# A change to a kernel

A Trainium2 kernel in raw Bass. Each change is traced through the code before it is run; then its result is given, and at the end why.

## The inputs

From the reference program:

~~~python
D_MODEL = 1024
BATCH = 1
SEQ = 1024
DEPTH = 2
PLE_DIM = 256
N_HEADS_DIFF = 4
DIFF_HEAD_DIM = 128
DIFF_HALF = DIFF_HEAD_DIM // 2
N_HEADS_FOX = 4
FOX_HEAD_DIM = 128
DIFF_W = N_HEADS_DIFF * DIFF_HEAD_DIM
FOX_W = N_HEADS_FOX * FOX_HEAD_DIM
MIX_W_EVEN = DIFF_W + FOX_W
EVEN_IN = 3 * DIFF_W + 3 * FOX_W + N_HEADS_FOX
Q_BLOCK = 128
GLA_HEADS = 4
GLA_DK = (D_MODEL // 2) // GLA_HEADS
GLA_DV = D_MODEL // GLA_HEADS
GLA_LOWRANK = 16
GLA_GATE_NORM = 16.0
GLA_CHUNK = 64
MIX_W_ODD = GLA_HEADS * GLA_DV
ODD_IN = 2 * GLA_HEADS * GLA_DK + 2 * GLA_HEADS * GLA_DV + GLA_LOWRANK
D_FF = 4 * D_MODEL
EPS = 1e-6
N_EVEN = (DEPTH + 1) // 2
N_ODD = DEPTH // 2
kernel_name = "hybrid_diff_fox_gla_trunk"
_drawn_inputs = setup_inputs
def setup_inputs(seed: int = 0) -> dict:
    key = jax.random.key(seed)
    ks = jax.random.split(key, 32)
    def nrm(k, shape, scale):
        return jax.random.normal(k, shape, jnp.float32) * scale
    def gain(k, shape):
        return 1.0 + 0.02 * jax.random.normal(k, shape, jnp.float32)
    return {
        "x": nrm(ks[0], (BATCH, SEQ, D_MODEL), 1.0),
        "p": nrm(ks[1], (DEPTH, BATCH, SEQ, PLE_DIM), 1.0),
        "norm_mix": gain(ks[2], (DEPTH, D_MODEL)),
        "norm_mlp": gain(ks[3], (DEPTH, D_MODEL)),
        "norm_ple": gain(ks[4], (DEPTH, D_MODEL)),
        "norm_final": gain(ks[5], (D_MODEL,)),
        "even_w_in": nrm(ks[6], (N_EVEN, D_MODEL, EVEN_IN), D_MODEL ** -0.5),
        "even_b_f": jax.random.uniform(ks[7], (N_EVEN, N_HEADS_FOX), jnp.float32, 1.0, 4.0),
        "lam_q1": nrm(ks[8], (N_EVEN, DIFF_HALF), 0.1),
        "lam_k1": nrm(ks[9], (N_EVEN, DIFF_HALF), 0.1),
        "lam_q2": nrm(ks[10], (N_EVEN, DIFF_HALF), 0.1),
        "lam_k2": nrm(ks[11], (N_EVEN, DIFF_HALF), 0.1),
        "diff_subln": gain(ks[12], (N_EVEN, DIFF_HEAD_DIM)),
        "even_w_o": nrm(ks[13], (N_EVEN, MIX_W_EVEN, D_MODEL), MIX_W_EVEN ** -0.5),
        "odd_w_in": nrm(ks[14], (N_ODD, D_MODEL, ODD_IN), D_MODEL ** -0.5),
        "odd_w_gk": nrm(ks[15], (N_ODD, GLA_LOWRANK, GLA_HEADS * GLA_DK), GLA_LOWRANK ** -0.5),
        "odd_b_gk": nrm(ks[16], (N_ODD, GLA_HEADS * GLA_DK), 0.1),
        "gla_onorm": gain(ks[17], (N_ODD, GLA_DV)),
        "odd_w_o": nrm(ks[18], (N_ODD, MIX_W_ODD, D_MODEL), MIX_W_ODD ** -0.5),
        "w_up": nrm(ks[19], (DEPTH, D_MODEL, D_FF), D_MODEL ** -0.5),
        "w_down": nrm(ks[20], (DEPTH, D_FF, D_MODEL), D_FF ** -0.5),
        "w_ple_gate": nrm(ks[21], (DEPTH, D_MODEL, D_MODEL), D_MODEL ** -0.5),
        "w_ple_proj": nrm(ks[22], (DEPTH, PLE_DIM, D_MODEL), PLE_DIM ** -0.5),
    }
def setup_inputs(seed=0):
    import zlib
    import numpy as np
    out = dict(_drawn_inputs(seed))
    spreads = {}
    factors = {'norm_ple': 49.634,
     'norm_final': 7.282,
     'lam_k1': 8.0,
     'lam_q2': 8.0,
     'diff_subln': 5.114,
     'odd_b_gk': 3.101,
     'gla_onorm': 30.901,
     'norm_mlp': 2.786}
    for name, (base, spread) in spreads.items():
        noise = np.random.default_rng([zlib.crc32(name.encode()), seed]).standard_normal(out[name].shape)
        drawn = base * np.exp(spread * noise) if base else spread * noise
        out[name] = __import__('jax').numpy.asarray(drawn.astype(out[name].dtype))
    for name, factor in factors.items():
        out[name] = (out[name] * factor).astype(out[name].dtype)
    return out
~~~

## The kernel

This version passes the check below. Parts that the changes do not touch are left out, as marked.

~~~python
from contextlib import ExitStack
import concourse.bass as bass
from concourse import mybir
from concourse.alu_op_type import AluOpType as ALU
F32 = mybir.dt.float32
F32R = mybir.dt.float32r
I32 = mybir.dt.int32
ACT = mybir.ActivationFunctionType
AX = mybir.AxisListType.X
ds = bass.ds
P = 128
D = 1024
SEQ = 1024
KT = D // P
HALF = SEQ // 2
NQT = SEQ // P
FF = 4 * D
CHUNKS = FF // HALF
UPS = HALF // P
FOLDED = CHUNKS - 1
PAIRS = KT // 2
BLOCKS = 7
# ... lines 23 to 63 left out
class Idx:
    def __init__(self, c, terms=()):
        self.c, self.terms = c, tuple(terms)
    def __add__(self, n):
        if isinstance(n, Idx):
            return Idx(self.c + n.c, self.terms + n.terms)
        return Idx(self.c + n, self.terms)
    def times(self, m):
        return Idx(self.c * m, [(k * m, r) for k, r in self.terms])
    def half(self):
        return Idx(self.c // 2, [(k // 2, r) for k, r in self.terms])
    @property
    def parity(self):
        assert all(k % 2 == 0 for k, _ in self.terms)
        return self.c % 2
    def at(self, add=0):
        v = self.c + add
        for k, r in self.terms:
            v = r * k + v
        return v
    def cols(self, n, scale=None, add=0):
        s = self.times(n if scale is None else scale)
        return ds(s.at(add), n)
# ... lines 87 to 115 left out
PLAN = [plan_layer(0), plan_layer(1)]
FOLD = [("A11", "B11", "A", True), ("S1", "T1", "D", True), ("A12", "B21", "A", False), ("S2", "T2", "B", True),
        ("S3", "T3", "E", True), ("S4", "B22", "D", False), ("A22", "T4", "E", True)]
W_BLOCK = [f[0] for f in FOLD]
X_BLOCK = [f[1] for f in FOLD]
A_RAW = {"A11": 0, "A12": 1, "A21": 2, "A22": 3}
S_RAW = {"S1": 0, "S2": 1, "S3": 2, "S4": 3}
# ... lines 123 to 125 left out
def folded_chunk(layer, c):
    return layer * FOLDED + c
def hid_base(layer, c):
    return layer * (2 * BLOCKS * FOLDED + 2 * UPS) + 2 * BLOCKS * c
def build_trunk(nc, x_t, p_t, panels, pairs, gains, b_f, lam_vec, g_sub, w_gk, b_gk, g_on, out_t):
    m_dram = nc.dram_tensor("level_masks", [P, 8 * P], F32, kind="Internal").ap()
    h_dram = nc.dram_tensor("h_spill", [KT, P, SEQ], F32, kind="Internal").ap()
    ctx = ExitStack()
    with ctx:
# ... lines 135 to 168 left out
        b_hi, b_lo, o_raw, pt_hi, pt_lo = m["b_hi"], m["b_lo"], m["o_raw"], m["pt_hi"], m["pt_lo"]
# ... lines 170 to 183 left out
        wraw = sb("wraw", [P, 2, KT, P])
# ... lines 185 to 192 left out
        zt, zs, cm, q1_rest = m["zt"], m["zs"], m["cm"], m["q1_rest"]
# ... lines 194 to 221 left out
        w_loaded = [sem("w_loaded0"), sem("w_loaded1")]
        w_hi_ready, w_lo_ready = sem("w_hi_ready"), sem("w_lo_ready")
        unit_ready, unit_free = sem("unit_ready"), sem("unit_free")
        x_hi_ready, x_lo_ready = sem("x_hi_ready"), sem("x_lo_ready")
        sq_ready, sq_added = sem("sq_ready"), sem("sq_added")
# ... lines 227 to 250 left out
        w_sums_ready, blk_hi_ready, blk_lo_ready = sem("w_sums_ready"), sem("blk_hi_ready"), sem("blk_lo_ready")
        fold_done, m1_ready, fold_read, fold_added = (sem("fold_done"), sem("m1_ready"), sem("fold_read"),
# ... lines 253 to 268 left out
            return hd.times(NQT) + (DIFF_HEADS * NQT + i)
        def second_halves(a, lv):
            hb = 64 >> lv
            return a.rearrange("p (b n) -> p b n", n=2 * hb)[:, :, hb:2 * hb]
        def state_c(c):
            return state[:, c % 2]
# ... lines 275 to 284 stand in the diff
        def _(sp):
            def load_panel(p):
                if not (isinstance(p.at(), int) and p.at() < 2):
                    sp.wait_ge(w_lo_ready, p.at(-1))
                sp.dma_start(wraw[:, p.parity].rearrange("p k m -> p (k m)"),
                             panels[p.cols(1)].rearrange("a p n -> p (a n)")).then_inc(w_loaded[p.parity], 16)
            def load_panels(first, count):
                if count % 2:
                    load_panel(Idx(first))
                    first, count = first + 1, count - 1
                with sp.Fori(0, count // 2) as i:
                    for s in range(2):
                        load_panel(Idx(first + s, [(2, i)]))
            for layer, st in enumerate(PLAN):
                if layer == 0:
                    load_panel(Idx(0))
                    sp.dma_start(h[:, 0], x_t[0]).then_inc(x_loaded[0], 16)
                    load_panel(Idx(1))
                    for o in range(2, KT, 2):
                        sp.dma_start(h[:, o], x_t[o]).then_inc(x_loaded[o], 16)
# ... lines 305 to 307 left out
                def wo_and_residual(o, first):
                    if first and layer == 1:
                        sp.wait_ge(gla_o, GLA_HEADS * NQT)
                        sp.wait_ge(h_spilled, 16 * KT)
                        residual(o, first)
                    for s in range(2):
                        load_panel(o + (st["wo"] + s))
                    if first and layer == 0:
                        sp.wait_ge(o_evacuated, 4 * HEADS + 1)
                    if not (first and layer == 1):
                        residual(o, first)
                def residual(o, first):
                    src = x_t if layer == 0 else h_dram
                    for s in range(2):
                        if not (first and layer == 0):
                            sp.wait_ge(h_loaded[s], (o.half() + 4 * layer).times(16).at())
                        sp.dma_start(h[:, (o + s).cols(1)].rearrange("p a n -> p (a n)"),
                                     src[(o + s).cols(1)].rearrange("a p n -> p (a n)")).then_inc(h_loaded[s], 16)
# ... lines 326 to 348 stand in the diff
                    if o < KT - FINAL_GP:
                        sp.wait_ge(final_ready, (KT - FINAL_GP) * half + o + 2)
                    else:
                        sp.wait_ge(final_gp, FINAL_GP * half + o - (KT - FINAL_GP) + 2)
                    sp.dma_start(out_t[o:o + 2, :, half_cols(half)].rearrange("a p n -> p a n"),
                                 h[:, o:o + 2, half_cols(half)]).then_inc(out_stored, 16)
            sp.wait_ge(out_stored, 16 * KT)
        @block.tensor
        def _(pe):
# ... lines 358 to 366 left out
            def unit(p, half, hi, lo, x_base=None, k_order=range(KT), places=range(KT), half_major=False):
                s, u = p.parity, p.times(2) + half
                if 0 in places:
                    if half == 0:
                        pe.wait_ge(w_lo_ready, p.at(1))
# ... lines 372 to 379 left out
                if KT - 1 in places:
                    last.then_inc(unit_ready, 1)
            def panel(p, hi, lo, x_base=None, norm=None, k_order=range(KT), begun=0, half_major=False):
                for half in range(2):
                    unit(p, half, hi, lo, x_base, k_order, range(begun, KT), half_major)
                    if norm is not None and half == 0:
                        norm_sums(norm)
# ... lines 387 to 394 left out
            def stage(p, count, hi, lo, x_base=None, norm=None, k_order=range(KT), begun=0, half_major=False):
                if x_base is not None:
                    for s in range(2):
                        first = s == 0
# ... lines 399 to 557 left out
            def rest_of_layer(layer):
# ... lines 559 to 561 left out
                def folded_pair(c, q):
                    pair = PAIRS * folded_chunk(layer, c) + q
                    read = 6 * (pair - 1)
                    for j, (_, _, bank, start) in enumerate(FOLD):
                        pe.wait_ge(blk_lo_ready, BLOCKS * pair + j + 1)
                        if j == 0 and pair:
                            pe.wait_ge(fold_read, read + 2)
                        if j == 1 and pair:
                            pe.wait_ge(fold_read, read + 5)
                        if j == 2:
                            pe.wait_ge(m1_ready, pair + 1)
                        if j == 4 and pair:
                            pe.wait_ge(fold_read, read + 6)
                        if j == 5:
                            pe.wait_ge(fold_read, read + 6 + 1)
                        if j == 6:
                            pe.wait_ge(fold_read, read + 6 + 4)
                        for kk in range(2):
                            if q == 0 and (j == 0 or kk == 1):
                                pe.wait_ge(hid_lo_ready, hid_base(layer, c) + BLOCKS * kk + j + 1)
                            last = product(BANK[bank], blk(whi, layer, j)[:, kk], blk(wlo, layer, j)[:, kk],
                                           hid_hi[:, j, kk], hid_lo[:, j, kk], start and kk == 0, kk == 1)
                        last.then_inc(fold_done, 1)
                def plain_pair(q):
                    n, first = st["down"] + q, PAIRS * layer + q
                    pe.wait_ge(w_lo_ready, n + 1)
                    for i in range(2):
                        for half in range(2):
                            if i == 0 and q:
                                pe.wait_ge(first_free, 2 * (first - 1) + half + 1)
                            if i == 1:
                                pe.wait_ge(unit_free, 2 * n + half - 1)
                            out = gemm_ps[:, half] if i else to_ps[:, half_cols(half)]
                            for o in range(UPS):
                                kk, r = o // 2, o % 2
                                if q == 0 and i == 0:
                                    pe.wait_ge(hid_lo_ready, hid_base(layer, FOLDED) + 2 * o + half + 1)
                                x, k = X_RAW[LOAN[r, half]], 2 * (2 * i + r) + kk
# ... lines 600 to 615 stand in the diff
                    s = p % 2
                    pe.wait_ge(w_lo_ready, p + 1)
                    if j == 0:
                        pe.wait_ge(p_lo_ready, layer + 1)
                    half = j // 2
                    wh = whi[:, s].rearrange("p k m -> p (k m)")
                    wl = wlo[:, s].rearrange("p k m -> p (k m)")
                    for e in range(2):
                        if j:
                            pe.wait_ge(unit_free, 2 * p + e - 1)
                        elif e == 1:
                            pe.wait_ge(norm_ms, 2 * (st["norm"] + 3))
# ... lines 628 to 633 left out
                        last.then_inc(unit_ready, 1)
                panel(Idx(st["gate"] + 5), b_hi, b_lo)
                stage(Idx(st["gate"] + 6), KT - 2, b_hi, b_lo)
            st = PLAN[0]
            pe.wait_ge(const_ready, 1)
            for k in range(KT):
                if k == KT - 1:
                    norm_sums(st["norm"])
                for p in range(2):
                    if k == 0:
                        pe.wait_ge(w_lo_ready, p + 1)
                    for half in range(2):
# ... lines 646 to 649 left out
                        if k == KT - 1:
                            last.then_inc(unit_ready, 1)
            pe.wait_ge(ph_ready, 1)
            for n, out in enumerate((s_ps[:, 1], gemm_ps[:].rearrange("p h n -> p (h n)"))):
                p = st["heads"] + 1 + n
                pe.wait_ge(w_lo_ready, p + 1)
                if n:
                    pe.wait_ge(unit_free, 2)
                for half in range(2):
# ... lines 659 to 661 left out
                    last.then_inc(unit_ready, 1)
# ... lines 663 to 682 left out
        def _(gp):
# ... lines 684 to 702 left out
            def add_squares(n, o, half):
                a = o.times(2) + (16 * n + half)
                gp.wait_ge(sq_ready, a.at(1))
                return a
            def tile_squares(n, o, first):
                for half in range(2):
                    a = add_squares(n, o, half)
                    if first:
                        if n >= 1:
                            gp.wait_ge(norm_sum, 2 * n)
                        nc.gpsimd.tensor_copy(sumsq[:, half], zs[:, half]).then_inc(sq_added, 1)
# ... lines 714 to 741 left out
            for layer, st in enumerate(PLAN):
# ... lines 743 to 751 left out
                def w_sum(c, q, name):
                    pair = PAIRS * folded_chunk(layer, c) + q
                    k = S_RAW[name]
                    if name == "S1":
                        gp.wait_ge(pair_loaded[q % 2], 16 * (2 * folded_chunk(layer, c) + q // 2 + 1))
                    if pair:
                        gp.wait_ge(blk_lo_ready, BLOCKS * (pair - 1) + W_BLOCK.index(name) + 1)
                    a11, a12, a21, a22 = (raw_blk(layer, q, n) for n in ("A11", "A12", "A21", "A22"))
                    if name in ("S2", "S4"):
                        gp.wait_ge(w_sums_ready, 4 * pair + k)
                    in0, in1, op = {"S1": (a21, a22, ALU.add), "S2": (w_sums[:, 0], a11, ALU.subtract),
                                    "S3": (a11, a21, ALU.subtract), "S4": (a12, w_sums[:, 1], ALU.subtract)}[name]
                    nc.gpsimd.tensor_tensor(w_sums[:, k], in0, in1, op).then_inc(w_sums_ready, 1)
                def x_sum(c, kk, which):
                    done = 8 * folded_chunk(layer, c) + 4 * kk
                    raw = 2 * UPS * (CHUNKS * layer + c) + 4 * kk
                    b11, b12, b21, b22 = (hid_raw[:, X_RAW[n], kk] for n in ("B11", "B12", "B21", "B22"))
                    t1, v = hid_raw[:, X_RAW["T1"], kk], hid_raw[:, X_RAW["T4"], kk]
# ... lines 770 to 776 left out
                def fold_add(c, q, o, half, u, read):
                    gp.wait_ge(fold_read, 6 * (PAIRS * folded_chunk(layer, c) + q) + read)
                    out = h[:, 2 * q + o, half_cols(half)]
                    nc.gpsimd.tensor_tensor(out, out, u, ALU.add).then_inc(fold_added, 1)
                for c in range(FOLDED):
                    x_sum(c, 0, SUMS_T1)
                    x_sum(c, 0, SUMS_V)
                    x_sum(c, 0, SUMS_T3)
                    x_sum(c, 0, SUMS_T4)
                    for name in S_RAW:
                        w_sum(c, 0, name)
                    x_sum(c, 1, SUMS_T1)
                    x_sum(c, 1, SUMS_V)
                    w_sum(c, 1, "S1")
                    w_sum(c, 1, "S2")
                    x_sum(c, 1, SUMS_T3)
                    x_sum(c, 1, SUMS_T4)
                    w_sum(c, 1, "S3")
                    w_sum(c, 1, "S4")
                    for q in range(PAIRS):
                        if 1 <= q < PAIRS - 1:
                            w_sum(c, q + 1, "S1")
                        if q:
                            fold_add(c, q - 1, 1, 0, u3[:], 6)
                        if 1 <= q < PAIRS - 1:
                            for name in ("S2", "S3", "S4"):
                                w_sum(c, q + 1, name)
                        fold_add(c, q, 1, 1, u3[:], 4)
                        fold_add(c, q, 0, 1, u2, 5)
                    fold_add(c, PAIRS - 1, 1, 0, u3[:], 6)
                all_squares(st["norm"] + 2)
                gp.wait_ge(unit_ready, 2 * st["gate"])
# ... lines 809 to 813 left out
                all_squares(st["norm"] + 3, spill if layer == 0 else None)
# ... lines 815 to 822 left out
        def _(act):
# ... lines 824 to 826 left out
            def w_hi(p):
                if p.at() is not None and isinstance(p.at(), int) and p.at() >= PANELS:
                    return
                act.wait_ge(w_loaded[p.parity], p.half().times(16).at(16))
                if not (isinstance(p.at(), int) and p.at() < 2):
                    act.wait_ge(unit_ready, p.times(2).at(-2))
                A(whi[:, p.parity], wraw[:, p.parity], ACT.Copy).then_inc(w_hi_ready, 1)
            def finish(n, o, half, next_hi):
                a = o.times(2) + (16 * n + half)
# ... lines 836 to 845 stand in the diff
                for half in range(2):
                    act.wait_ge(norm_sum, 2 * n + half + 1)
                    r = rstd[:, half_cols(half)]
                    A(r, s_ps[:, 0, half_cols(half)], ACT.Ln, scale=1.0 / D, bias=eps).then_inc(norm_ms, 1)
                    act.wait_ge(norm_ms, 2 * n + half + 1)
                    A(r, r, ACT.Exp, scale=-0.5).then_inc(norm_root, 1)
            def taker(share, first, work):
                taken = [0]
                def take(point):
                    for u in range(taken[0], share.complete(point)):
                        work(first + u // 2, u)
# ... lines 857 to 877 left out
            def attention(hd, diff, share, following, next_diff):
# ... lines 879 to 884 left out
                def exps(i, mp):
                    n = (i + 1) * P
                    act.wait_ge(negmax_ready, task(hd, i, mp, diff).at(1))
                    pair = mp if diff else i % 2
# ... lines 889 to 895 left out
                if not diff:
                    A(v_t[:], o_raw[:, hd.cols(1, scale=1, add=-SUB_LAG)].rearrange("p a n -> p (a n)"),
                      ACT.Square).then_inc(sub_sq, 1)
                if last_head:
                    act.wait_ge(unit_ready, 2 * PLAN[0]["wo"])
# ... lines 901 to 948 left out
            def output_gate(p, halves=(0, 1)):
                for half in halves:
                    act.wait_ge(unit_free, p.times(2).at(half + 1))
                    A(zs[:, half], zt[:, half], ACT.Sigmoid).then_inc(sig_ready, 1)
                ln_exp_tables()
            def gla_head(hd, share, first, following):
# ... lines 955 to 979 left out
                for t, dst in enumerate((dec, lev)):
                    last = A(dst[:], o_raw1[:, (hd.times(2) + t).cols(1)].rearrange("p a n -> p (a n)"), ACT.Square)
# ... lines 982 to 994 left out
            def rest_of_layer(layer):
                st = PLAN[layer]
                def wo(o):
                    for half in range(2):
                        act.wait_ge(unit_free, (o + st["wo"]).times(2).at(half + 1))
                        finish(st["norm"] + 1, o, half, b_hi)
                    w_hi(o + (st["wo"] + 2))
                pairs(KT, wo)
# ... lines 1003 to 1008 stand in the diff
                        A(hid_hi[:, x, kk], zt[:, half], ACT.Square).then_inc(hid_hi_ready, 1)
                    A(hid_raw[:, X_RAW[name], kk], zt[:, half], ACT.Square).then_inc(raw_ready, 1)
                def block_hi(c, kk, name):
                    done = 8 * folded_chunk(layer, c) + 4 * kk
                    if name == "T1":
                        act.wait_ge(x_sums_ready, done + SUMS_T1)
                    if name == "T2":
                        act.wait_ge(t2_ready, 2 * folded_chunk(layer, c) + kk + 1)
                    if name == "T3":
                        act.wait_ge(x_sums_ready, done + SUMS_T3)
                    if name == "B22":
                        act.wait_ge(raw_ready, 2 * UPS * (CHUNKS * layer + c) + 4 * kk + 4)
                    if name == "T4":
                        act.wait_ge(x_sums_ready, done + SUMS_T4)
                    A(hid_hi[:, X_BLOCK.index(name), kk], hid_raw[:, X_RAW[name], kk],
                      ACT.Copy).then_inc(hid_hi_ready, 1)
                def w_blk_hi(c, q, j):
                    pair, name = PAIRS * folded_chunk(layer, c) + q, W_BLOCK[j]
                    if name == "A11":
                        act.wait_ge(pair_loaded[q % 2], 16 * (2 * folded_chunk(layer, c) + q // 2 + 1))
                    if name in S_RAW:
                        act.wait_ge(w_sums_ready, 4 * pair + S_RAW[name] + 1)
# ... lines 1031 to 1037 stand in the diff
                    pair = PAIRS * folded_chunk(layer, c) + q
                    act.wait_ge(fold_done, BLOCKS * pair + 1)
                    if pair:
# ... lines 1041 to 1054 stand in the diff
                    w_hi(Idx(n + 3))
                    for name in ("T2", "T3", "B22", "T4"):
# ... lines 1057 to 1087 stand in the diff
                            if i == 0:
                                act.wait_ge(first_free, 2 * (PAIRS * layer + q) + half + 1)
                            else:
                                act.wait_ge(unit_free, 2 * (st["down"] + q) + half + 1)
                            finish(st["norm"] + 2, Idx(2 * q + i), half, b_hi)
                    w_hi(Idx(st["down"] + q + 2))
                act.wait_ge(p_loaded, 16 * (layer + 1))
                A(a_hi[:, 4:6], p_raw[:], ACT.Copy).then_inc(p_hi_ready, 1)
                norm_root_of(st["norm"] + 2)
                def sigmoid(p, o, half):
                    act.wait_ge(unit_free, p.times(2).at(half + 1))
                    act.wait_ge(sq_added, (o.times(2) + (16 * (st["norm"] + 3) + half)).at(-1))
                    A(zs[:, half], zt[:, half], ACT.Sigmoid).then_inc(sig_ready, 1)
                def finish_gated(o, half):
                    act.wait_ge(h_ready, o.times(2).at(16 * layer + half + 1))
                    finish(st["norm"] + 3, o, half, a_hi if layer == 0 else None)
# ... lines 1104 to 1170 left out
            act.wait_ge(unit_ready, 2 * st["wo"])
# ... lines 1172 to 1182 left out
        def _(dve):
            steps = Chain(dve, v_step)
            V = nc.vector
            def w_lo(p):
                if isinstance(p.at(), int) and p.at() >= PANELS:
                    return
                dve.wait_ge(w_hi_ready, p.at(1))
                V.tensor_tensor(wlo[:, p.parity], wraw[:, p.parity], whi[:, p.parity],
                                ALU.subtract).then_inc(w_lo_ready, 1)
            def tile_of(t, o, half):
                return t[:, o.cols(1), half_cols(half)].rearrange("p a n -> p (a n)")
            def split_lo(n, o, half, x, hi, lo):
                dve.wait_ge(x_hi_ready, x.at(1))
                V.scalar_tensor_tensor(tile_of(lo, o, half), tile_of(h, o, half), gcol[:, o.cols(1, add=KT * n)],
                                       tile_of(hi, o, half), ALU.mult, ALU.subtract).then_inc(x_lo_ready, 1)
# ... lines 1198 to 1201 left out
            def evacuate_raw(hd, u, src=None):
                p = hd.times(3) + (PLAN[0]["heads"] + u // 2)
                half = u % 2
                src = bank(half) if src is None else src
                dve.wait_ge(unit_ready, p.times(2).at(half + 1))
# ... lines 1207 to 1210 left out
                else:
                    V.tensor_tensor(dst, src, rstd[:, half_cols(half)], ALU.mult).then_inc(unit_free, 1)
# ... lines 1213 to 1347 left out
            def keep_gate(p, u):
                half = u % 2
                dve.wait_ge(unit_ready, p.times(2).at(half + 1))
# ... lines 1351 to 1357 left out
            def last_gates(p):
# ... lines 1359 to 1362 left out
                def evacuate(half):
                    dve.wait_ge(unit_ready, p.times(2).at(half + 1))
# ... lines 1365 to 1477 left out
            def rest_of_layer(layer):
                st = PLAN[layer]
                def wo(o):
                    for half in range(2):
# ... lines 1482 to 1484 left out
                        dve.wait_ge(unit_ready, u.at(1))
# ... lines 1486 to 1491 left out
                def relu(c, o, half):
                    n, raw = st["mlp"] + UPS * c + o, 2 * UPS * (CHUNKS * layer + c) + 2 * (o - 1) + half + 1
                    if raw > 0:
                        dve.wait_ge(raw_ready, raw)
                    dve.wait_ge(unit_ready, 2 * n + half + 1)
                    V.scalar_tensor_tensor(zt[:, half], bank(half), 0.0, rstd[:, half_cols(half)], ALU.max,
                                           ALU.mult).then_inc(unit_free, 1)
                def make_t2(c, kk):
                    f = folded_chunk(layer, c)
                    dve.wait_ge(raw_ready, 2 * UPS * (CHUNKS * layer + c) + 4 * kk + 4)
                    dve.wait_ge(x_sums_ready, 8 * f + 4 * kk + SUMS_V)
                    t = hid_raw[:, X_RAW["T2"], kk]
                    V.tensor_tensor(t, hid_raw[:, X_RAW["B22"], kk], t, ALU.subtract).then_inc(t2_ready, 1)
                def block_lo(c, kk, name):
                    j, sums = X_BLOCK.index(name), 8 * folded_chunk(layer, c) + 4 * kk
                    if name == "B11":
                        dve.wait_ge(x_sums_ready, sums + SUMS_T1)
                    if name == "B21":
                        dve.wait_ge(x_sums_ready, sums + SUMS_V)
                    if name == "B22":
                        dve.wait_ge(x_sums_ready, sums + SUMS_T4)
                    dve.wait_ge(hid_hi_ready, hid_base(layer, c) + BLOCKS * kk + j + 1)
                    V.tensor_tensor(hid_lo[:, j, kk], hid_raw[:, X_RAW[name], kk], hid_hi[:, j, kk],
                                    ALU.subtract).then_inc(hid_lo_ready, 1)
                def w_blk_lo(c, q, j):
                    pair, name = PAIRS * folded_chunk(layer, c) + q, W_BLOCK[j]
                    dve.wait_ge(blk_hi_ready, BLOCKS * pair + j + 1)
                    src = w_sums[:, S_RAW[name]] if name in S_RAW else raw_blk(layer, q, name)
                    V.tensor_tensor(blk(wlo, layer, j), src, blk(whi, layer, j),
                                    ALU.subtract).then_inc(blk_lo_ready, 1)
                def add_bank(c, q, j, o, half):
                    pair = PAIRS * folded_chunk(layer, c) + q
                    dve.wait_ge(fold_done, BLOCKS * pair + j + 1)
                    out = h[:, 2 * q + o, half_cols(half)]
                    V.tensor_tensor(out, BANK[FOLD[j][2]], out, ALU.add).then_inc(fold_read, 1)
                def make_u2(c, q):
                    pair = PAIRS * folded_chunk(layer, c) + q
                    dve.wait_ge(fold_done, BLOCKS * pair + 4)
                    dve.wait_ge(m1_ready, pair + 1)
                    if pair:
                        dve.wait_ge(fold_added, 3 * (pair - 1) + 2)
                    V.tensor_tensor(u2, BANK["B"], m1, ALU.add).then_inc(fold_read, 1)
                def make_u3(c, q):
                    pair = PAIRS * folded_chunk(layer, c) + q
                    dve.wait_ge(fold_done, BLOCKS * pair + 5)
                    dve.wait_ge(fold_read, 6 * pair + 3)
# ... lines 1538 to 1547 stand in the diff
                    block_lo(c, 0, "T1")
                    relu(c, 1, 1)
                    w_lo(Idx(n + 3))
                    block_lo(c, 0, "B21")
                    make_t2(c, 0)
                    block_lo(c, 0, "T2")
                    block_lo(c, 0, "T3")
                    relu(c, 2, 0)
# ... lines 1556 to 1592 stand in the diff
                        add_bank(c, q, 5, 0, 1)
                        later[4]()
# ... lines 1595 to 1623 stand in the diff
                norm_scale(n - 1)
                def gate_in(p, half):
                    dve.wait_ge(unit_ready, p.times(2).at(half + 1))
                    V.tensor_tensor(zt[:, half], bank(half), rstd[:, half_cols(half)], ALU.mult).then_inc(unit_free, 1)
                def gate_out(o, half):
                    g = o.times(2) + half
                    dve.wait_ge(sig_ready, g.at((0 if layer == 0 else SIG_GATE1) + 1))
                    steps.link(V.tensor_tensor(zt[:, half], zs[:, half], tile_of(pp, o, half), ALU.mult))
                    V.tensor_tensor(tile_of(h, o, half), tile_of(h, o, half), zt[:, half], ALU.add).then_inc(h_ready, 1)
                def next_lo(o, half):
                    if layer == 0:
                        split_lo(n, o, half, o.times(2) + (PLAN[1]["x_mix"] + half), a_hi, a_lo)
# ... lines 1636 to 1648 left out
                for j in range(4):
                    for e in range(2):
                        o = 4 * (j % 2) + 2 * e
                        dve.wait_ge(unit_ready, 2 * (st["ple"] + j) + e + 1)
# ... lines 1653 to 1692 left out
            for half in range(2):
                dve.wait_ge(unit_ready, half + 1)
# ... lines 1695 to 1725 left out
            for half in range(2):
                dve.wait_ge(unit_ready, 2 * st["mix"] + half + 1)
# ... lines 1728 to 1757 left out
def kernel(**inputs):
# ... lines 1759 to 1762 left out
    def panel(w):
        k, n = w.shape
        return w.reshape(k // P, P, n // P, P).transpose(2, 1, 0, 3).reshape(n // P, P, -1)
# ... lines 1766 to 1819 left out
~~~

## The check

Each version is built for the chip and then run in the instruction-level simulator with its race detector on. The run must end, and the outputs must be finite and agree with the reference within bounds. A version can fail by a data race, a semaphore race, a deadlock, NaN or inf, wrong values, a read of memory that it has not written, or a refusal by the build. The simulator fills memory that was never written with NaN and refuses most reads of bytes that still belong to an earlier tile.

## Change 1, to the kernel above

~~~diff
--- before.py
+++ after.py
@@ -275,10 +275,10 @@
         def map_rows(mp):
             return slice(64 * mp, 64 * mp + 64)
         def blk(t, layer, j):
-            return t[:, (PLAN[layer]["mlp"] + j // 4) % 2, (j % 4) * 2:(j % 4) * 2 + 2]
+            return t[:, (PLAN[layer]["mlp"] + 1 + j // 4) % 2, (j % 4) * 2:(j % 4) * 2 + 2]
         def raw_blk(layer, q, name):
             i = A_RAW[name]
-            return wraw[:, (PLAN[layer]["mlp"] + q) % 2, 2 * i:2 * i + 2]
+            return wraw[:, (PLAN[layer]["mlp"] + 1 + q) % 2, 2 * i:2 * i + 2]
         def half_cols(half):
             return slice(half * HALF, (half + 1) * HALF)
         @block.sync
@@ -326,23 +326,24 @@
                 wo_and_residual(Idx(0), True)
                 with sp.Fori(1, KT // 2) as i:
                     wo_and_residual(Idx(0, [(2, i)]), False)
-                for c in range(CHUNKS):
-                    for o in range(UPS):
-                        n = st["mlp"] + UPS * c + o
-                        if c and o < 2:
-                            sp.wait_ge(blk_lo_ready, BLOCKS * (PAIRS * folded_chunk(layer, c - 1) + 3 + o))
-                            sp.dma_start(wraw[:, n % 2].rearrange("p k m -> p (k m)"),
-                                         panels[n]).then_inc(w_loaded[n % 2], 16)
-                        else:
-                            load_panel(Idx(n))
-                    for q in range(PAIRS if c < FOLDED else 0):
+                for o in range(UPS):
+                    load_panel(Idx(st["mlp"] + o))
+                for c in range(FOLDED):
+                    n, last = st["mlp"] + UPS * (c + 1), PAIRS * folded_chunk(layer, c) + PAIRS - 1
+                    load_panel(Idx(n))
+                    for q in range(PAIRS):
                         pair = PAIRS * folded_chunk(layer, c) + q
                         if q < 2:
-                            sp.wait_ge(w_lo_ready, st["mlp"] + UPS * c + 2 + q + 1)
+                            sp.wait_ge(w_lo_ready, n + q)
                         else:
                             sp.wait_ge(blk_lo_ready, BLOCKS * (pair - 1))
-                        sp.dma_start(wraw[:, (st["mlp"] + q) % 2].rearrange("p k m -> p (k m)"),
+                        sp.dma_start(wraw[:, (st["mlp"] + 1 + q) % 2].rearrange("p k m -> p (k m)"),
                                      pairs[pair]).then_inc(pair_loaded[q % 2], 16)
+                    for o in (1, 2):
+                        sp.wait_ge(blk_lo_ready, BLOCKS * (last - 1 + o))
+                        sp.dma_start(wraw[:, (n + o) % 2].rearrange("p k m -> p (k m)"),
+                                     panels[n + o]).then_inc(w_loaded[(n + o) % 2], 16)
+                    load_panel(Idx(n + 3))
                 load_panels(st["down"], PAIRS + 4 + KT)
             for half in range(2):
                 for o in range(0, KT, 2):
@@ -600,16 +601,16 @@
                                 last = product(out, whi[:, n % 2, k], wlo[:, n % 2, k], hid_hi[:, x, kk],
                                                hid_lo[:, x, kk], o == 0, o == UPS - 1)
                             last.then_inc(unit_ready if i else first_ready, 1)
-                for c in range(CHUNKS):
-                    for o in range(UPS):
-                        first = c == 0 and o == 0
-                        panel(Idx(st["mlp"] + UPS * c + o), b_hi, b_lo, Idx(st["x_mlp"]) if first else None,
-                              st["norm"] + 1 if first else None)
+                panel(Idx(st["mlp"]), b_hi, b_lo, Idx(st["x_mlp"]), st["norm"] + 1)
+                for c in range(FOLDED):
+                    for o in range(1, UPS + 1):
+                        panel(Idx(st["mlp"] + UPS * c + o), b_hi, b_lo)
                     for q in range(PAIRS):
-                        if c < FOLDED:
-                            folded_pair(c, q)
-                        else:
-                            plain_pair(q)
+                        folded_pair(c, q)
+                for o in range(1, UPS):
+                    panel(Idx(st["mlp"] + UPS * FOLDED + o), b_hi, b_lo)
+                for q in range(PAIRS):
+                    plain_pair(q)
                 panel(Idx(st["gate"]), b_hi, b_lo, Idx(st["x_ple"]), st["norm"] + 2)
                 for j in range(4):
                     p = st["ple"] + j
@@ -836,10 +837,10 @@
                 src = h[:, o.cols(1), half_cols(half)].rearrange("p a n -> p (a n)")
                 if not (isinstance(a.at(), int) and a.at() < 2):
                     act.wait_ge(sq_added, a.at(-1))
-                A(zs[:, half], src, ACT.Square).then_inc(sq_ready, 1)
                 if next_hi is not None:
                     A(next_hi[:, o.cols(1), half_cols(half)].rearrange("p a n -> p (a n)"), src, ACT.Copy,
                       scale=gcol[:, o.cols(1, add=KT * n)]).then_inc(x_hi_ready, 1)
+                A(zs[:, half], src, ACT.Square).then_inc(sq_ready, 1)
             def ln_exp_tables():
                 nc.scalar.preload_act_table_set("natural_log_exp_and_others")
             def norm_root_of(n):
@@ -1003,6 +1004,8 @@
                 norm_root_of(st["norm"] + 1)
                 def square(c, o, half):
                     act.wait_ge(unit_free, 2 * (st["mlp"] + UPS * c + o) + half + 1)
+                    if c and o == 0 and half == 0:
+                        act.wait_ge(fold_done, BLOCKS * (PAIRS * folded_chunk(layer, c) - 1) + X_BLOCK.index("T3") + 1)
                     name, kk = LOAN[o % 2, half], o // 2
                     if c == FOLDED or name in ("B11", "B21"):
                         x = X_RAW[name] if c == FOLDED else X_BLOCK.index(name)
@@ -1031,7 +1034,7 @@
                     if q:
                         act.wait_ge(fold_done, BLOCKS * (pair - 1) + j + 1)
                     else:
-                        act.wait_ge(unit_ready, 2 * (st["mlp"] + UPS * c + 2 + j // 4) + 2)
+                        act.wait_ge(unit_ready, 2 * (st["mlp"] + UPS * c + 3 + j // 4) + 2)
                     src = w_sums[:, S_RAW[name]] if name in S_RAW else raw_blk(layer, q, name)
                     A(blk(whi, layer, j), src, ACT.Copy).then_inc(blk_hi_ready, 1)
                 def copy_m1(c, q):
@@ -1041,14 +1044,15 @@
                         act.wait_ge(fold_read, 6 * (pair - 1) + 3)
                     A(m1, BANK["A"], ACT.Copy).then_inc(m1_ready, 1)
                 def next_up(c, o):
-                    pair = PAIRS * folded_chunk(layer, c) + PAIRS - 1
-                    act.wait_ge(fold_done, BLOCKS * pair + (4 if o == 0 else BLOCKS))
-                    w_hi(Idx(st["mlp"] + UPS * (c + 1) + o))
+                    if c:
+                        pair = PAIRS * folded_chunk(layer, c) - 1
+                        act.wait_ge(fold_done, BLOCKS * pair + (4 if o == 1 else BLOCKS))
+                    w_hi(Idx(st["mlp"] + UPS * c + o))
                 for c in range(FOLDED):
                     n = st["mlp"] + UPS * c
                     square(c, 0, 0)
                     square(c, 0, 1)
-                    w_hi(Idx(n + 2))
+                    next_up(c, 2)
                     block_hi(c, 0, "T1")
                     square(c, 1, 0)
                     square(c, 1, 1)
@@ -1057,31 +1061,27 @@
                         block_hi(c, 0, name)
                     square(c, 2, 0)
                     square(c, 2, 1)
+                    w_hi(Idx(n + 4))
                     block_hi(c, 1, "T1")
-                    for j in range(4):
-                        w_blk_hi(c, 0, j)
                     square(c, 3, 0)
                     square(c, 3, 1)
-                    copy_m1(c, 0)
-                    block_hi(c, 1, "T2")
-                    block_hi(c, 1, "T3")
-                    block_hi(c, 1, "B22")
-                    w_blk_hi(c, 0, 4)
-                    block_hi(c, 1, "T4")
-                    w_blk_hi(c, 0, 5)
-                    w_blk_hi(c, 0, 6)
+                    for j, name in enumerate(("T2", "T3", "B22", "T4")):
+                        w_blk_hi(c, 0, j)
+                        block_hi(c, 1, name)
+                    for j in range(4, BLOCKS):
+                        w_blk_hi(c, 0, j)
                     for q in range(PAIRS):
-                        if q:
-                            copy_m1(c, q)
+                        copy_m1(c, q)
                         for j in range(BLOCKS if q < PAIRS - 1 else 0):
                             w_blk_hi(c, q + 1, j)
-                    next_up(c, 0)
-                    next_up(c, 1)
-                n = st["mlp"] + UPS * FOLDED
-                for o in range(UPS):
+                    next_up(c + 1, 1)
+                square(FOLDED, 0, 0)
+                square(FOLDED, 0, 1)
+                next_up(FOLDED, 2)
+                for o in range(1, UPS):
                     square(FOLDED, o, 0)
                     square(FOLDED, o, 1)
-                    w_hi(Idx(n + o + 2))
+                    w_hi(Idx(st["mlp"] + UPS * FOLDED + o + 2))
                 for q in range(PAIRS):
                     for i in range(2):
                         for half in range(2):
@@ -1538,10 +1538,10 @@
                     if pair:
                         dve.wait_ge(fold_added, 3 * (pair - 1) + 3)
                     V.tensor_tensor(u3[:], BANK["E"], u2, ALU.add).then_inc(fold_read, 1)
+                relu(0, 0, 0)
+                relu(0, 0, 1)
                 for c in range(FOLDED):
                     n = st["mlp"] + UPS * c
-                    relu(c, 0, 0)
-                    relu(c, 0, 1)
                     w_lo(Idx(n + 2))
                     relu(c, 1, 0)
                     block_lo(c, 0, "B11")
@@ -1556,37 +1556,34 @@
                     block_lo(c, 0, "B22")
                     block_lo(c, 0, "T4")
                     relu(c, 2, 1)
-                    for j in range(4):
-                        w_blk_lo(c, 0, j)
+                    w_lo(Idx(n + 4))
                     relu(c, 3, 0)
                     block_lo(c, 1, "B11")
                     block_lo(c, 1, "T1")
+                    relu(c, 3, 1)
                     block_lo(c, 1, "B21")
-                    relu(c, 3, 1)
                     make_t2(c, 1)
+                    w_blk_lo(c, 0, 0)
                     block_lo(c, 1, "T2")
+                    w_blk_lo(c, 0, 1)
+                    block_lo(c, 1, "T3")
+                    w_blk_lo(c, 0, 2)
+                    block_lo(c, 1, "B22")
+                    w_blk_lo(c, 0, 3)
+                    relu(c + 1, 0, 0)
+                    block_lo(c, 1, "T4")
+                    relu(c + 1, 0, 1)
+                    for j in range(4, BLOCKS):
+                        w_blk_lo(c, 0, j)
                     for q in range(PAIRS):
                         later = [lambda j=j: w_blk_lo(c, q + 1, j) for j in range(BLOCKS)]
                         if q == PAIRS - 1:
-                            later = [lambda: None] * 3 + [lambda: w_lo(Idx(n + UPS))] + [lambda: None] * 3
+                            later = [lambda: None] * 4 + [lambda: w_lo(Idx(n + UPS + 1))] + [lambda: None] * 2
                         add_bank(c, q, 1, 1, 1)
-                        if q == 0:
-                            block_lo(c, 1, "T3")
-                            w_blk_lo(c, 0, 4)
-                        else:
-                            later[0]()
+                        later[0]()
                         add_bank(c, q, 2, 0, 0)
-                        if q == 0:
-                            block_lo(c, 1, "B22")
-                            w_blk_lo(c, 0, 5)
-                        else:
-                            later[1]()
+                        later[1]()
                         make_u2(c, q)
-                        if q == 0:
-                            block_lo(c, 1, "T4")
-                            w_blk_lo(c, 0, 6)
-                            later[0]()
-                            later[1]()
                         later[2]()
                         make_u3(c, q)
                         later[3]()
@@ -1595,29 +1592,35 @@
                         add_bank(c, q, 6, 1, 0)
                         later[5]()
                         later[6]()
-                    w_lo(Idx(n + UPS + 1))
+                w_lo(Idx(st["mlp"] + UPS * FOLDED + 2))
                 for o in range(UPS):
                     for half in range(2):
-                        relu(FOLDED, o, half)
+                        if o:
+                            relu(FOLDED, o, half)
                         x, kk = X_RAW[LOAN[o % 2, half]], o // 2
                         dve.wait_ge(hid_hi_ready, hid_base(layer, FOLDED) + 2 * o + half + 1)
                         dve.wait_ge(raw_ready, 2 * UPS * (CHUNKS * layer + FOLDED) + 2 * o + half + 1)
                         V.tensor_tensor(hid_lo[:, x, kk], hid_raw[:, x, kk], hid_hi[:, x, kk],
                                         ALU.subtract).then_inc(hid_lo_ready, 1)
-                    w_lo(Idx(st["mlp"] + UPS * FOLDED + o + 2))
+                    if o:
+                        w_lo(Idx(st["mlp"] + UPS * FOLDED + o + 2))
                 dve.wait_ge(fold_added, 3 * PAIRS * folded_chunk(layer, FOLDED))
+                def split_of(t):
+                    split_lo(st["norm"] + 2, Idx(t // 2), t % 2, Idx(t + st["x_ple"]), b_hi, b_lo)
                 for q in range(PAIRS):
                     for i in range(2):
                         for half in range(2):
-                            o, out = Idx(2 * q + i), h[:, 2 * q + i, half_cols(half)]
+                            t, out = 4 * q + 2 * i + half, h[:, 2 * q + i, half_cols(half)]
                             if i == 0:
                                 dve.wait_ge(first_ready, 2 * (PAIRS * layer + q) + half + 1)
                                 V.tensor_tensor(out, to_ps[:, half_cols(half)], out, ALU.add).then_inc(first_free, 1)
                             else:
                                 dve.wait_ge(unit_ready, 2 * (st["down"] + q) + half + 1)
                                 V.tensor_tensor(out, bank(half), out, ALU.add).then_inc(unit_free, 1)
-                            split_lo(st["norm"] + 2, o, half, Idx(4 * q + 2 * i + half + st["x_ple"]), b_hi, b_lo)
+                            if t:
+                                split_of(t - 1)
                     w_lo(Idx(st["down"] + q + 2))
+                split_of(4 * PAIRS - 1)
                 n = st["norm"] + 3
                 dve.wait_ge(p_hi_ready, layer + 1)
                 V.tensor_tensor(a_hi[:, 6:8], p_raw[:], a_hi[:, 4:6], ALU.subtract).then_inc(p_lo_ready, 1)
~~~

### Trace

**Step 1. Hunks in order.**
- `blk`, `raw_blk`: slot parity of `whi`/`wlo`/`wraw` for folded blocks flips (`mlp + 1`).
- Sync: panel n+4 loads before the chunk's pairs; n+5 and n+6 load under `blk_lo_ready`; n+7 loads plainly.
- PE: panel `mlp+4c+4` runs before the folded pairs of chunk c.
- ACT `finish`: Copy (`x_hi_ready`) goes before Square (`sq_ready`).
- ACT `square`: new `fold_done` wait. `w_blk_hi`: `unit_ready` wait moved by one panel. `next_up` is re-indexed.
- ACT chunk body: `w_hi(n+4)` is added, `w_blk_hi` 0..3 are interleaved with `block_hi(c, 1, T2/T3/B22/T4)`, and `copy_m1(c, 0)` moves later.
- DVE chunk body: relu of the next chunk's tile 0 moves in, `w_lo(n+4)` moves earlier, and kk=1 lo blocks interleave with `w_blk_lo`.
- DVE tail: `split_lo` lags one tile behind the h add.
- GpSimd: no hunk. Its order of `x_sum` and `w_sum` is as printed.

**Step 2. Raw slots (sync).** Take mlp = n for chunk 0. Pair q=0 goes into slot (n+1)%2, last holding panel n+3. Its wait is `w_lo_ready >= n+4`, so panels through n+3 are split. q=1 goes into slot n%2, last holding panel n+4, and waits for n+5. q=2 waits `BLOCKS*(pair-1)` = 7, so pair 0 is fully split. Panel n+5 shares q=2's slot and waits 7*last = 21. Panel n+6 shares q=3's slot and waits 28. `load_panel(n+7)` waits for the split of n+5. Each wait covers the previous owner of the slot.

**Step 3. Split weight slots.** `w_blk_hi(c,0,j)` with j<4 writes slot (mlp+1)%2, last read by panel n+3. The wait is `2*(n+3)+2`, the end of that panel. For j≥4 it is panel n+4 and slot mlp%2, which matches. `next_up(c+1, 1)` writes the j<4 slot after `fold_done` 7*pair+4, and `next_up(c, 2)` writes the other after 7*pair+7. The `w_lo` order is n+2, n+3, n+4, then n+5 at q=3, then n+6: no index is skipped or repeated.

**Step 4. Early relu.** Does `relu(c+1, 0, half)` overwrite `zt` before its square reads it? For c=0 the raw value is 8 - 2 + half + 1 = 7 or 8. Those are squares (3,0) and (3,1), the last readers of the two halves. PE panel n+4 needs `w_lo(n+4)`, which DVE issues after `relu(c, 2, 1)`, so no cycle arises there.

**Step 5. `square(c, 0, 0)` over live blocks.** It waits for `fold_done` through j=4 of the previous last pair. For a folded chunk the only hi blocks it can write are B11 (0) or B21 (2), both read by then. For chunk FOLDED the index is `X_RAW[name]`, whose table is left out, so that case is not settled here.

**Step 6. Does the new ACT interleave agree with GpSimd's order?** After `square(c, 3, 1)` ACT issues:
`w_blk_hi 0, block_hi T2, w_blk_hi 1, block_hi T3, w_blk_hi 2, block_hi B22, w_blk_hi 3, block_hi T4`.
`block_hi(c, 1, "T3")` has `act.wait_ge(x_sums_ready, done + SUMS_T3)` with done = 8f + 4. In layer 0, chunk 0, that is 4 + SUMS_T3.

GpSimd's unchanged order is `x_sum(c,1,T1)`, `x_sum(c,1,V)`, `w_sum(c,1,"S1")`, `w_sum(c,1,"S2")`, and only then `x_sum(c,1,T3)`. The T3 count for kk=1 therefore comes after both weight sums.

**Step 7. What those weight sums need.** For c=0, q=1, pair = 1. `w_sum` waits `blk_lo_ready, BLOCKS * (pair - 1) + W_BLOCK.index(name) + 1`. `W_BLOCK` is A11, S1, A12, S2, S3, S4, A22.
- S1: value 2. DVE reaches `w_blk_lo(0, 0, 1)` after T2's lo part. It needs `w_blk_hi(0, 0, 1)`, which ACT issues before T3. This is met. `pair_loaded[1]` is met through `w_lo(n+4)`.
- S2: value 4. It needs `w_blk_lo(0, 0, 3)`, which waits `blk_hi_ready >= 4`, the increment of `w_blk_hi(0, 0, 3)`. ACT issues that after `block_hi(0, 1, "T3")`.

**Step 8. The cycle.** ACT at T3 waits for GpSimd's `x_sum(0,1,T3)`. GpSimd is before it, in `w_sum(0,1,"S2")`, waiting for DVE's fourth `blk_lo_ready`. DVE cannot give it without ACT's fourth `blk_hi_ready`, which stands behind T3 in ACT's stream. The Trainium skill's PSUM page states ScalarE, VectorE and GpSimdE queues as strict FIFO, so nothing overtakes.

**Step 9. Can another increment release it?** The SUMS constants and the body of `x_sum` are left out. The stride of 8 per chunk and 4 per kk matches one increment per call, four calls per kk. The names follow the call order, so T3 is the third, and only the blocked call supplies it. `blk_lo_ready` is incremented only in the printed `w_blk_lo`, in order; its value before the fourth is at most 3. DVE also stops at its own `block_lo(c, 1, "T3")`, before `w_blk_lo` 2. The earlier ACT order issued `w_blk_hi` 0..3 before `square(c, 3, 0)`, and DVE issued `w_blk_lo` 0..3 before `relu(c, 3, 0)`; so S2 had its count of 4 early. The rearrangement removed that lead.

**Step 10. Remaining places.** In `finish`, Copy now precedes Square, yet Square still waits for `sq_added`, and GpSimd reads `zs` only after `sq_ready`. `split_of` covers t = 0..15 once each in order, with the last after the loop; of DVE's work ACT's `finish` needs only the h adds, so the lag makes no cycle. PE's panel n+4 uses the gemm banks under `unit_free` as the other up panels do; the `BANK` table is left out.

**Step 11. Weighing.** The slot and count arithmetic holds where its lines are printed. The four-way wait of step 8 depends on program order alone, occurs in the first folded chunk of layer 0 on every schedule, and precedes the possible concern in step 5. The forecast is a hang, with ACT, GpSimd and DVE waiting on each other and PE starved behind them.

Verdict before the run: it deadlocks (chance of passing: 4 in 100).

### Result

The version deadlocked.

~~~text
DeadlockException: Deadlock detected!
simulate(): machine quiescent with 10 timeline(s) still parked — deadlock:
  Core 0: ACT waits for PL, PL waits for DVE, DVE waits for ACT.
  The program has branches, so an instruction said to be still to come may never run.
  Core 0: ACT is stuck at I-15717 (Activation, kernel.py:1026): x_sums_ready (Sem181) is 6 and must be >= 7. PL I-13399 (TensorTensor, kernel.py:777) would add 1, but comes 2 instructions after I-13396, where PL is stuck; 105 more instructions would add to it.
  Core 0: PL is stuck at I-13396 (EventSemaphore, just before kernel.py:765): blk_lo_ready (Sem175) is 2 and must be >= 4. DVE I-20005 (TensorTensor, kernel.py:1520) would add 1, but comes 1 instruction after I-20003, where DVE is stuck; 389 more instructions would add to it.
  Core 0: DVE is stuck at I-20003 (TensorTensor, kernel.py:1514): hid_hi_ready (Sem183) is 11 and must be >= 12. ACT I-15717 (Activation, kernel.py:1026) would add 1, but ACT is stuck at it; 200 more instructions would add to it.
  Core 0: PE is stuck at I-4072 (EventSemaphore, just before kernel.py:360): blk_lo_ready (Sem175) is 2 and must be >= 3. DVE I-20005
~~~

## Trying a fix

Step 8 found this cycle. ACT's `x_sums_ready` 6 of 7 is T3 for kk=1; PL's `blk_lo_ready` 2 of 4 is `w_sum(0, 1, "S2")`; DVE's `hid_hi_ready` 11 of 12 is its T3. PE's line, cut short, shows 2 of 3. Moving S2 behind both sums keeps the new interleave.

~~~diff
--- before.py
+++ after.py
@@ -790,7 +790,7 @@
                     x_sum(c, 1, SUMS_V)
                     w_sum(c, 1, "S1")
-                    w_sum(c, 1, "S2")
                     x_sum(c, 1, SUMS_T3)
                     x_sum(c, 1, SUMS_T4)
+                    w_sum(c, 1, "S2")
                     w_sum(c, 1, "S3")
                     w_sum(c, 1, "S4")
~~~

T3's sum now follows only S1, which PL already passed at count 2, so ACT can reach `w_blk_hi` 3 and S2 gets its 4. Both semaphores keep their count order, and S2 to S4 still precede pair 1. The waits inside `x_sum` are left out, but kk=0 runs T3 and T4 without a weight sum between. What remains open is a hidden fault in the left-out `BANK` or `X_RAW` tables; a pass is likely. Chance of passing: 86 in 100.

The patched version passed the check.

The pass confirms that with S2 behind T3 and T4 the wait cycle is gone and no further fault shows; the patched version was not run on a chip. It cures the fault and keeps the change. It gives up S2's early place, now behind both sums' waits. "T3's sum now follows only S1" is too narrow: T1, V and pair 0's four weight sums also precede it.

## Why change 1 failed

The deciding rule is that a queue in strict order cannot reach an increment standing behind a wait which depends on it. It comes from the code's waits and the Trainium skill's PSUM page, which calls the ScalarE, VectorE and GpSimdE queues strict FIFO.

Before the change, ACT and DVE issued blocks 0 to 3 ahead of the kk=1 T3 work, which protected GpSimd's order. By that rule a chip would hang too; not run.

The trace in hindsight. The forecast was right, by the real cause; steps 6 to 8 decided it. Step 9 names DVE's stop at T3, so the count stays at 2, within its "at most 3".

False in step 11: "four-way wait of step 8". The cycle has three members, ACT, GpSimd and DVE; PE only waits on it.

Step 9 rested on the left-out SUMS constants and `x_sum` body; the message bears its reading out. Step 5 left chunk FOLDED open, and step 10 the `BANK` table. The patched version leaves those lines as they are and passes, so the check found no fault there.

To carry over. When the work of some engines is interleaved anew, walk every other engine's stream against it, the unchanged ones too: for each producer call, list the waits of the calls issued before it and check that their increments do not stand behind its consumer, either in the consumer's own stream or through the waits of another engine.
